# A change to a kernel

A Trainium2 kernel in raw Bass. Each change is traced through the code before it is run; then its result is given, and at the end why.

## The inputs

From the reference program:

~~~python
D_MODEL = 1024
BATCH = 1
SEQ = 256
DEPTH = 2
N_A_LAYERS = DEPTH // 2
N_B_LAYERS = DEPTH - N_A_LAYERS
CHUNK = 128
A_EXPAND = 2
A_WIDTH = A_EXPAND * D_MODEL
A_GROUPS = 16
A_GROUP_DIM = A_WIDTH // A_GROUPS
HEAD_DIM = 64
N_Q_HEADS = D_MODEL // HEAD_DIM
N_KV_HEADS = max(1, N_Q_HEADS // 8)
Q_PER_KV = N_Q_HEADS // N_KV_HEADS
B_WIDTH = N_Q_HEADS * HEAD_DIM
KV_WIDTH = N_KV_HEADS * HEAD_DIM
WINDOW = 128
ROPE_THETA = 10000.0
EPS = 1e-5
N_MIXERS = 2
N_RET_LAYERS = (DEPTH + 1) // 2
N_MLA_LAYERS = DEPTH // 2
DN_ALPHA = (2.0 * DEPTH) ** 0.25
DN_BETA = (8.0 * DEPTH) ** -0.25
LN_EPS = 1e-5
ROPE_BASE = 10000.0
RET_HEADS = 4
RET_DK = D_MODEL // RET_HEADS
RET_DV = 2 * RET_DK
RET_HK = RET_HEADS * RET_DK
RET_HV = RET_HEADS * RET_DV
RET_IN = 2 * RET_HK + 2 * RET_HV
RET_CHUNK = 128
MLA_HEADS = 8
MLA_NOPE = 128
MLA_ROPE = 64
MLA_VDIM = 128
MLA_Q_RANK = 384
MLA_KV_RANK = 256
MLA_IN = MLA_Q_RANK + MLA_KV_RANK + MLA_ROPE
MLA_QBLOCK = 128
PEER_HEADS = 8
def setup_inputs(seed=0):
    out = dict(first_inputs(seed))
    for name, value in second_inputs(seed + 1).items():
        if name != "x":
            out[name + "_2"] = value
    return out
def setup_inputs(seed=0):
    import zlib
    import numpy as np
    out = dict(_drawn_inputs(seed))
    spreads = {}
    factors = {'a_norm_g': 5.345,
     'a_ln_g': 8.0,
     'a_ln_b': 8.0,
     'a_bs': 8.0,
     'kv_norm_g': 8.0,
     'b_kv': 4.573,
     'b_norm_g': 8.0,
     'b_bq': 8.0,
     'b_sinks': 3.894,
     'ret_gn_g_2': 8.0,
     'ret_gn_b_2': 8.0,
     'mla_q_norm_2': 8.0,
     'mla_kv_norm_2': 8.0,
     'peer_u_2': 2.94}
    for name, (base, spread) in spreads.items():
        noise = np.random.default_rng([zlib.crc32(name.encode()), seed]).standard_normal(out[name].shape)
        drawn = base * np.exp(spread * noise) if base else spread * noise
        out[name] = __import__('jax').numpy.asarray(drawn.astype(out[name].dtype))
    for name, factor in factors.items():
        out[name] = (out[name] * factor).astype(out[name].dtype)
    return out
~~~

## The kernel

This version passes the check below. Parts that the changes do not touch are left out, as marked.

~~~python
from contextlib import ExitStack
import numpy as np
import concourse.bass as bass
from concourse import mybir
P = 128
T = 256
NB = T // P
D = 1024
DC = D // P
W_A = 2048
RING = 2
SPLIT = 4
GATED = 28
GROUPS = T // 4
EPS = 1e-5
ALPHA = 4.0 ** 0.25
HEADS_B, KVH, DH = 16, 2, 64
RET_H, RET_DK, RET_DV = 4, 256, 512
MLA_H, Q_RANK, KV_RANK, ROPE = 8, 384, 256, 64
PK_H, NKEYS, TOPK = 8, 128, 16
NEG = -1.0e30
LOWEST = -3.0e38
SLAB_STAGES = [
# ... lines 24 to 30 left out
UNITS = {"b": 12, "m": 8}
PV_AFTER = {"b": [1, 3, 7, 11], "m": [1, 3, 5, 7]}
AHEAD = 3
def attention_order(name):
    n, out, values = UNITS[name], [], 0
    for k in range(min(AHEAD, n)):
        out.append(("s", k))
    for k in range(n):
        out.append(("t", k))
        while values < len(PV_AFTER[name]) and (PV_AFTER[name][values] < k or k == n - 1):
            out.append(("v", values))
            values += 1
        if k + AHEAD < n:
            out.append(("s", k + AHEAD))
    return out
def attention_stages(name):
    return [(f"{name}_{kind}{k}", 1) for kind, k in attention_order(name)]
X_STAGES = [
    ("a_tr", 4), ("a_sv", 8), ("b_tr", 4), ("b_ktr", 1), ("b_qtr", 4),
    *attention_stages("b"),
    ("r_tr", 4), ("r_s", 4), ("r_y", 8), ("r_yt", 8),
    ("p_tr0", 4), ("p_s0", 8), ("p_kt0", 2), ("p_w0", 64), ("p_y0", 4), ("p_yr0", 4),
    ("m_tr", 4), ("m_ct", 3), ("m_krt", 1), ("m_qr", 2), ("m_qn", 4), ("m_kv", 8), ("m_qrt", 2),
    *attention_stages("m"),
    ("p_tr1", 4), ("p_s1", 8), ("p_kt1", 2), ("p_w1", 64), ("p_y1", 4), ("p_yr1", 4),
]
def first_index(stages):
    at, out = 0, {}
    for name, n in stages:
        out[name] = at
        at += n
    return out, at
SLAB0, N_SLABS = first_index(SLAB_STAGES)
X0, _ = first_index(X_STAGES)
SLABS = dict(SLAB_STAGES)
XTILES = dict(X_STAGES)
def gives_tile(name, n):
    return name not in ("v0", "v1", "m_q", "m_kv") and (name not in ("a_out", "r_out") or n % 2 == 1)
def tiles_before(slab):
    return sum(1 for name, count in SLAB_STAGES for n in range(count)
               if gives_tile(name, n) and SLAB0[name] + n < slab and (SLAB0[name] + n) % 4 == slab % 4)
COLS = [("a_g", 8), ("kv_g", 8), ("b_g", 8), ("gn_g", 16), ("gn_b", 16), ("m_qg", 3), ("m_kvg", 2), ("invf", 1)]
ROWS = [("ln_g", 2048), ("ln_b", 2048), ("bs", 2048), ("bq", 1024), ("bkv", 256), ("sinks", 16),
        ("decay", 8), ("invf_row", 32), ("fin_g", 1024),
        ("mix0", 2048), ("ffn0", 2048), ("mix1", 2048), ("ffn1", 2048)]
COL0, N_COLS = first_index(COLS)
ROW0, N_ROWS = first_index(ROWS)
ROWN = dict(ROWS)
def build(nc, h_kept, slabs, x_in, cols_in, rows_in, ws_in, keys_in, pos_row, pos_col, rope_in, diff_in, out):
    f32, u32, i32 = mybir.dt.float32, mybir.dt.uint32, mybir.dt.int32
    f32r = mybir.dt.float32r
    ALU, ACT, AX = mybir.AluOpType, mybir.ActivationFunctionType, mybir.AxisListType
    ctx = ExitStack()
    with ctx:
        def sb(name, shape, dt=f32):
            return ctx.enter_context(nc.sbuf_tensor(name, shape, dt))
        made = {}
        def sem(name):
            if name not in made:
                made[name] = ctx.enter_context(nc.semaphore(name))
            return made[name]
        def twin(name, shape, dt, other):
            return nc.alloc_sbuf_tensor_at(name, shape, dt, offset=other)
        def here():
            return (nc.sbuf_base + 31) // 32 * 32
        big_at = here()
        big = sb("big", [P, NKEYS * T])
        ring = [sb(f"ring{i}", [P, 2048]) for i in range(RING)]
        w_hi = sb("w_hi", [P, SPLIT, 1024], f32r)
        w_lo = sb("w_lo", [P, SPLIT, 1024], f32r)
# ... lines 101 to 105 left out
        ident = sb("ident", [P, P])
# ... lines 107 to 118 left out
        G = [ctx.enter_context(nc.psum_tensor(f"G{i}", [P, 512], f32)) for i in range(4)]
        X = [ctx.enter_context(nc.psum_tensor(f"X{i}", [P, 512], f32)) for i in range(4)]
        def shaped(a, shape):
            if len(shape) == 1:
                return a
            names = "abcd"[:len(shape)]
            return a.rearrange(f"p ({' '.join(names)}) -> p {' '.join(names)}",
                               **dict(zip(names[1:], shape[1:])))
        def area(off, *shape):
            return shaped(big[:, off:off + int(np.prod(shape))], shape)
        def area_r(name, off, *shape):
            return shaped(twin(name, [P, int(np.prod(shape))], f32r, big_at + 4 * off)[:, :], shape)
        def col(name, i):
            return cols[:, COL0[name] + i:COL0[name] + i + 1]
        def bc(ap, axis, n):
            shape = list(ap.shape)
            shape.insert(axis, n)
            return ap.unsqueeze(axis).broadcast_to(shape)
# ... lines 137 to 169 left out
        TMP = area(25344, 1280)
# ... lines 171 to 174 left out
        R_D = area(13312, RET_H, 512)
# ... lines 176 to 195 left out
        M_qrT = area(7936, 4, T)
        M_kn = area(8960, MLA_H, T)
        M_v = area(11008, NB, MLA_H * P)
        M_s = area(13056, 16, T)
        M_pT = area(17152, MLA_H, 2, T)
        M_oTh = area_r("M_oTh", 21248, DC, T)
        M_oTl = area_r("M_oTl", 25856, DC, T)
        M_tmp = area(23296, 1280)
        K_q = area(0, 16, T)
        K_s = area(22528, NB, 16, NKEYS)
        K_cand = area(26624, PK_H, 256)
        K_eq = area(28672, PK_H, TOPK, TOPK)
        keysT = area(28672, 16, NKEYS)
        K_top = area(30720, 16, TOPK)
        K_iu = area(30976, 16, TOPK).bitcast(u32)
        K_if = area(31232, 16, TOPK)
        K_ts = area(31488, PK_H, TOPK)
        K_pu = area(31616, PK_H, TOPK).bitcast(u32)
        K_au = area(31744, PK_H, TOPK).bitcast(u32)
        K_af = area(31872, PK_H, TOPK)
        K_sum = mx[:, 0:PK_H]
        K_yT = area(0, DC, T)
        K_ungated = big[:, GATED * 512:]
        assert GATED * 512 <= 22528 and GROUPS == 2 * 32 and GATED + 32 <= 64
        picks = picksT[:, :, :].rearrange("p a t -> p (a t)").rearrange("p (b a k) -> p b a k", b=NB, a=3)
        units = {"b": [(B_s0[:, 4 * i:4 * i + 4, :], 4 * i) for i in range(4)]
                      + [(B_s1[:, 2 * i:2 * i + 2, :], 16 + 2 * i) for i in range(8)],
                 "m": [(M_s[:, 2 * i:2 * i + 2, :], 2 * i) for i in range(MLA_H)]}
        slab_loaded = [[sem(f"slab_loaded{i}_{half}") for half in range(2)] for i in range(RING)]
        hi_ready = sem("hi_ready")
        split_ready = sem("split_ready")
        half_done = sem("half_done")
        g_free = [sem(f"g_free{i}") for i in range(4)]
        x_full = sem("x_full")
        x_free = [sem(f"x_free{i}") for i in range(4)]
        dve_step, act_step, pool_step = sem("dve_step"), sem("act_step"), sem("pool_step")
        block = ctx.enter_context(nc.Block())
        def fours(eng, n):
            if n % 4 or n < 8:
                for j in range(n):
                    yield j, j
            else:
                with eng.Fori(0, n // 4) as it:
                    for j in range(4):
                        yield j, it * 4 + j
        def at(n, size):
            return bass.ds(n * size, size) if not isinstance(n, int) else slice(n * size, (n + 1) * size)
        def flat(ap):
            names = "abcd"[:len(ap.shape) - 1]
            return ap.rearrange(f"p {' '.join(names)} -> p ({' '.join(names)})")
        def x_tile(eng, stage, i):
            x = X0[stage] + i
            eng.wait_ge(x_full, x + 1)
            return X[x % 4], x_free[x % 4]
        def x_read(eng, stage, i=None):
            tiles = range(max(0, XTILES[stage] - 4), XTILES[stage]) if i is None else [i]
            for k in tiles:
                x = X0[stage] + k
                eng.wait_ge(x_free[x % 4], x // 4 + 1)
        def g_tile(eng, stage, j, n):
            s = SLAB0[stage] + j
            eng.wait_ge(half_done, n * 2 + 2 * (SLAB0[stage] + 1))
            return G[s % 4], g_free[s % 4]
        def g_read(eng, stage):
            for n in range(max(0, SLABS[stage] - 4), SLABS[stage]):
                if gives_tile(stage, n):
                    s = SLAB0[stage] + n
                    eng.wait_ge(g_free[s % 4], tiles_before(s) + 1)
# ... lines 264 to 269 left out
            def load(slot, half, slab):
                cols1024 = slice(half * 1024, (half + 1) * 1024)
                sp.dma_start(ring[slot][:, cols1024], slab[:, cols1024]).then_inc(slab_loaded[slot][half], 16)
# ... lines 273 to 288 left out
        def _(pe):
            def rounds(n):
                if n % 4 or n < 8:
                    for j in range(n):
                        yield j % 4, j // 4
                else:
                    with pe.Fori(0, n // 4) as it:
                        for j in range(4):
                            yield j, it
            def half_ready(s, r, half):
                pe.wait_ge(split_ready, r * 8 + (2 * s + half + 1))
                return 2 * (s % 2) + half
            def bank_free(s, r):
                before = tiles_before(s)
                if before or not isinstance(r, int) or r:
                    pe.wait_ge(g_free[s % 4], r + before)
            def triple(out, stationary, moving, start, stop):
                (a_hi, a_lo), (b_hi, b_lo) = stationary, moving
                nc.tensor.matmul(out, a_hi, b_hi, start=start, stop=False, skip_group_check=True)
                nc.tensor.matmul(out, a_hi, b_lo, start=False, stop=False, skip_group_check=True)
                return nc.tensor.matmul(out, a_lo, b_hi, start=False, stop=stop, skip_group_check=True)
# ... lines 310 to 329 left out
            def project(stage, src, k, rows, pairs=False, count=None, ready=None):
                s0, n = SLAB0[stage], SLABS[stage] if count is None else count
                if tiles_before(s0 + 3) == 0:
                    for j in range(4):
                        project_slab(s0 + j, 0, src, k, rows, None)
                    s0, n = s0 + 4, n - 4
                for j, r in rounds(n):
                    project_slab(s0 + j, r, src, k, rows, j % 2 if pairs else None, ready)
            def project_rows(stage, src, k):
                project(stage, src, k, True)
            def project_cols(stage, src, k):
                project(stage, src, k, False)
            def x_begin(stage, i):
                x = X0[stage] + i
                if x >= 4:
                    pe.wait_ge(x_free[x % 4], x // 4)
                return X[x % 4]
            def transpose_rows(stage, src, chunks=DC, tiles=None):
                for i in range(XTILES[stage]) if tiles is None else tiles:
                    tile = x_begin(stage, i)
                    for a in range(min(2, chunks - 2 * i)):
                        for b in range(NB):
                            c = 2 * i + a
                            last = nc.tensor.transpose(tile[:, a * T + b * P:a * T + (b + 1) * P],
                                                       src[:, b, c * P:(c + 1) * P], ident[:, :])
                    last.then_inc(x_full, 1)
            def transpose_blocks(stage, src, ready):
                tiles = [x_begin(stage, i) for i in range(4)]
                for b in range(NB):
                    pe.wait_ge(sem(ready), b + 1)
                    for c in range(DC):
                        o = c % 2 * T + b * P
                        last = nc.tensor.transpose(tiles[c // 2][:, o:o + P], src[:, b, c * P:(c + 1) * P], ident[:, :])
                        if b == NB - 1 and c % 2:
                            last.then_inc(x_full, 1)
            def attention(name, scores, transposes, values):
                for kind, k in attention_order(name):
# ... lines 367 to 378 left out
                    else:
                        for to, src in transposes(k):
                            last = nc.tensor.transpose(tile[:, to:to + P], src, ident[:, :])
                    last.then_inc(x_full, 1)
            hT = (hT_hi, hT_lo)
            cT = (M_cTh, M_cTl)
# ... lines 385 to 391 left out
            for i in range(8):
                tile = x_begin("a_sv", i)
                for a in range(2):
                    for b in range(NB):
                        g = 2 * i + a
                        last = nc.tensor.matmul(tile[:, a * T + b * P:a * T + (b + 1) * P],
                                                A_v[:, b, g * P:(g + 1) * P], A_ws[:, g, :], start=True, stop=True)
                last.then_inc(x_full, 1)
            project_cols("a_g", hT, DC)
            project("a_out", (A_yh, A_yl), DC, True, pairs=True, ready=sem("a_y_ready"))
# ... lines 402 to 408 left out
            for g in range(KVH):
                for b in range(NB):
                    last = nc.tensor.transpose(tile[:, g * T + b * P:g * T + (b + 1) * P],
                                               B_kdup[:, b, g, :, :].rearrange("p a d -> p (a d)"), ident[:, :])
            last.then_inc(x_full, 1)
            pe.wait_ge(sem("q_rotated"), 4)
            transpose_rows("b_qtr", B_q)
# ... lines 416 to 420 left out
            def b_scores(k, tile):
                heads, queries, keys = ((range(4 * k, 4 * k + 4), slice(0, P), P) if k < 4 else
                                        (range(2 * k - 8, 2 * k - 6), slice(P, T), T))
                for a, hd in enumerate(heads):
                    last = nc.tensor.matmul(tile[:, a * keys:(a + 1) * keys], B_qT[:, hd // 2, queries],
                                            kT[hd % 2][:, hd // 8, 0:keys], start=True, stop=True)
                return last
            def b_transposes(k):
                if k < 4:
                    return [(a * P, B_s0[:, 4 * k + a, :]) for a in range(4)]
                return [(a * T + c * P, B_s1[:, 2 * (k - 4) + a, c * P:(c + 1) * P]) for a in range(2) for c in range(2)]
            def v_of(b, hd):
                return B_vz[:, b, hd // 8, 64:192] if hd % 2 == 0 else B_vz[:, b, hd // 8, 0:128]
            def b_values(k, tile):
                b, i = k // 2, k % 2
                for a in range(4):
                    parts = [(2 * (4 * i + a) + e, kc) for e in range(2) for kc in range(b + 1)]
                    for n, (hd, kc) in enumerate(parts):
                        probs = B_pT0[:, hd, :] if b == 0 else B_pT1[:, hd, kc, :]
                        last = nc.tensor.matmul(tile[:, a * P:(a + 1) * P], v_of(kc, hd), probs,
                                                start=(n == 0), stop=(n == len(parts) - 1))
                return last
# ... lines 443 to 450 left out
            for hd in range(RET_H):
                tile = x_begin("r_s", hd)
                for m in range(NB):
                    for c in range(2):
                        last = nc.tensor.matmul(tile[:, m * T:(m + 1) * T], R_qk[:, 8 + 2 * hd + c, m * P:(m + 1) * P],
                                                R_qk[:, 2 * hd + c, :], start=(c == 0), stop=(c == 1))
                last.then_inc(x_full, 1)
            g_read(pe, "r_v")
            for i in range(8):
# ... lines 460 to 463 left out
                for m in range(NB):
                    last = nc.tensor.matmul(tile[:, :], R_s[:, hd, m, b * P:(b + 1) * P],
                                            R_v[:, m, hd * RET_DV:(hd + 1) * RET_DV], start=(m == 0), stop=(m == 1))
                last.then_inc(x_full, 1)
            project("r_g", hT, DC, False, count=4)
            pe.wait_ge(sem("r_yn_ready"), 1)
# ... lines 470 to 473 left out
            def experts(l):
# ... lines 475 to 479 left out
                for i in range(8):
                    tile = x_begin(f"p_s{l}", i)
                    for a in range(4):
                        hc = 4 * (i % 4) + a
                        last = nc.tensor.matmul(tile[:, a * P:(a + 1) * P], K_q[:, hc, (i // 4) * P:(i // 4 + 1) * P],
                                                keysT[:, hc, :], start=True, stop=True)
                    last.then_inc(x_full, 1)
                project(f"u{l}", hT, DC, False, count=GATED)
                for b in range(NB):
                    pe.wait_ge(sem(f"picks{l}"), b + 1)
                    tile = x_begin(f"p_kt{l}", b)
                    for a in range(3):
                        last = nc.tensor.transpose(tile[:, a * P:(a + 1) * P], picks[:, b, a, :], ident[:, :])
                    last.then_inc(x_full, 1)
                s0, w0 = SLAB0[f"u{l}"] + GATED, X0[f"p_w{l}"]
                with pe.Fori(0, 8) as it:
                    for j in range(4):
                        project_slab(s0 + j, it, hT, DC, False, None)
                        for g in range(2):
                            x = w0 + 2 * j + g
                            pe.wait_ge(x_free[x % 4], it * 2 + x // 4)
                            pe.wait_ge(sem(f"hot1_{l}"), it * 8 + (2 * j + g + 1))
                            pe.wait_ge(sem(f"hot2_{l}"), it * 8 + (2 * j + g + 1))
                            for q in range(4):
                                last = nc.tensor.matmul(X[x % 4][:, q * P:(q + 1) * P], hot[:, 1, g, q, :],
                                                        hot[:, 0, g, q, :], start=True, stop=True)
                            last.then_inc(x_full, 1)
                for n in range(GATED + 32, 64):
                    project_slab(SLAB0[f"u{l}"] + n, 0, hT, DC, False, None)
                s0, y0 = SLAB0[f"v{l}"], X0[f"p_y{l}"]
                for i in range(4):
                    pe.wait_ge(x_free[(y0 + i) % 4], (y0 + i) // 4)
                def v_slab(j, r, first, final):
                    for a in range(2):
                        q = half_ready(s0 + j, r, a)
                        pe.wait_ge(sem(f"gated_split{l}"), r * 8 + (2 * j + a + 1))
                        act = [x[:, (2 * j + a) % 4, :] for x in hT]
                        for c in range(DC):
                            w = [x[:, q, c * P:(c + 1) * P] for x in (w_hi, w_lo)]
                            last = triple(X[(y0 + c // 2) % 4][:, (c % 2) * T:(c % 2 + 1) * T], w, act,
                                          first and a == 0 and c % 2 == 0, final and a == 1)
                            if final and a == 1 and c % 2:
                                last.then_inc(x_full, 1)
                        if not (final and a == 1):
                            last.then_inc(half_done, 1)
                for j in range(4):
                    v_slab(j, 0, j == 0, False)
                with pe.Fori(1, 15) as it:
                    for j in range(4):
                        v_slab(j, it, False, False)
                for j in range(4):
                    v_slab(j, 15, False, j == 3)
                pe.wait_ge(x_full, y0 + 4)
                pe.sem_inc(half_done, 1)
                x_read(pe, f"p_y{l}")
                for i in range(4):
                    tile = x_begin(f"p_yr{l}", i)
                    for a in range(4):
                        c = 4 * (i % 2) + a
                        last = nc.tensor.transpose(tile[:, a * P:(a + 1) * P],
                                                   K_yT[:, c, (i // 2) * P:(i // 2 + 1) * P], ident[:, :])
                    last.then_inc(x_full, 1)
            experts(0)
            transpose_blocks("m_tr", h, "h_ffn0")
            x_read(pe, "m_tr")
            project_rows("m_in", hT, DC)
            pe.wait_ge(sem("cn_ready"), 1)
            transpose_rows("m_ct", M_cn, 5)
            pe.wait_ge(sem("kr_rotated"), 1)
            tile = x_begin("m_krt", 0)
            for b in range(NB):
                last = nc.tensor.transpose(tile[:, b * P:(b + 1) * P],
                                           M_kr[:, b, :, :].rearrange("p a d -> p (a d)"), ident[:, :])
            last.then_inc(x_full, 1)
            x_read(pe, "m_ct")
            def half_used(stage, i):
                pe.wait_ge(x_full, X0[stage] + i + 1)
                pe.sem_inc(half_done, 1)
            for j in range(SLABS["m_q"]):
                for half in range(2):
                    q = half_ready(SLAB0["m_q"] + j, 0, half)
                    stage, i = ("m_qr", half) if j == 0 else ("m_qn", 2 * (j - 1) + half)
                    tile = x_begin(stage, i)
                    for c in range(3):
                        for a in range(2):
                            o = tile[:, a * T:(a + 1) * T]
                            if j == 0:
                                last = triple(o, [x[:, c, a * P:(a + 1) * P] for x in cT],
                                              [x[:, q, c * T:(c + 1) * T] for x in (w_hi, w_lo)],
                                              c == 0 and a == 0, c == 2)
                            else:
                                last = triple(o, [x[:, q, c * T + a * P:c * T + (a + 1) * P] for x in (w_hi, w_lo)],
                                              [x[:, c, :] for x in cT], c == 0 and a == 0, c == 2)
                    last.then_inc(x_full, 1)
                    half_used(stage, i)
            for j in range(SLABS["m_kv"]):
                for half in range(2):
                    q = half_ready(SLAB0["m_kv"] + j, 0, half)
                    for a in range(2):
                        i = 4 * j + 2 * half + a
                        tile = x_begin("m_kv", i)
                        for c in range(2):
# ... lines 582 to 585 left out
                            for b in range(NB):
                                last = triple(tile[:, T + b * P:T + (b + 1) * P],
                                              [x[:, 3 + c, b * P:(b + 1) * P] for x in cT], v_w, False, c == 1)
                        last.then_inc(x_full, 1)
                    half_used("m_kv", i)
            pe.wait_ge(sem("mq_rotated"), 2)
# ... lines 592 to 598 left out
            def m_scores(hd, tile):
                for b in range(NB):
                    o = tile[:, b * T:(b + 1) * T]
                    nc.tensor.matmul(o, M_qn[:, hd, b * P:(b + 1) * P], M_kn[:, hd, :], start=True, stop=False)
                    last = nc.tensor.matmul(o, M_qrT[:, hd // 2, b * P:(b + 1) * P], krT[hd % 2], start=False, stop=True)
                return last
            def m_transposes(hd):
                return [(kc * T + b * P, M_s[:, 2 * hd + b, kc * P:(kc + 1) * P]) for kc in range(2) for b in range(NB)]
            def m_values(i, tile):
                for a in range(2):
                    hd = 2 * i + a
                    for kc in range(2):
                        last = nc.tensor.matmul(tile[:, a * T:(a + 1) * T], M_v[:, kc, hd * P:(hd + 1) * P],
                                                M_pT[:, hd, kc, :], start=(kc == 0), stop=(kc == 1))
                return last
# ... lines 614 to 619 left out
        def _(act):
            def row(dst, name, loaded="rows_loaded", a=0, n=None):
                n = ROWN[name] if n is None else n
                src = rows_in[0:1, ROW0[name] + a:ROW0[name] + a + n]
                act.dma_start(dst, src.broadcast_to([P, n])).then_inc(sem(loaded), 16)
            def norm_weights(name):
                row(lnw[:, 0, :], name, "lnw_loaded", 0, D)
                row(lnw[:, 1, :], name, "lnw_loaded", D, D)
# ... lines 628 to 641 left out
            def split(s, r=0):
                j = s % 2
                for half in range(2):
                    act.wait_ge(slab_loaded[j][half], r * 32 + 16 * (s // 2 + 1))
                    n = 2 * s + half - SPLIT
                    if n >= 0:
                        act.wait_ge(half_done, r * 8 + (n + 1))
                    nc.scalar.activation(w_hi[:, 2 * j + half, :], ring[j][:, half * 1024:(half + 1) * 1024],
                                         ACT.Copy).then_inc(hi_ready, 1)
            def slabs_of(stage, first=0, count=None):
                count = SLABS[stage] if count is None else count
                s0 = SLAB0[stage] + first
# ... lines 654 to 658 left out
                else:
                    with act.Fori(0, count // 4) as it:
                        for j in range(4):
                            yield j, it * 4 + (first + j)
                            split(s0 + j + RING, it)
            def only_split(stage, first=0, count=None):
                for _ in slabs_of(stage, first, count):
                    pass
            def root(name, n):
                act.wait_ge(sem(f"var_{name}"), 1)
                nc.scalar.activation(rstd[:, 0:n], rstd[:, 0:n], ACT.Sqrt).then_inc(sem(f"std_{name}"), 1)
            def round_T(stage, to, scale=None, tiles=4):
                for i in range(tiles):
                    tile, _ = x_tile(act, stage, i)
                    for dst, g in zip(to, scale or [None]):
                        if g is None:
                            last = nc.scalar.activation(flat(dst[:, 2 * i:2 * i + 2, :]), tile[:, :], ACT.Copy)
                            continue
                        for a in range(min(2, dst.shape[1] - 2 * i)):
                            last = nc.scalar.activation(dst[:, 2 * i + a, :], tile[:, a * T:(a + 1) * T], ACT.Copy,
                                                        scale=col(g, 2 * i + a))
                    last.then_inc(sem(f"rounded_{stage}"), 1)
            def take_T(stage, dst, tiles=(0, 2)):
                for i in tiles:
                    tile, free = x_tile(act, stage, i)
                    nc.scalar.activation(flat(dst[:, 2 * i:2 * i + 2, :]), tile[:, :], ACT.Copy).then_inc(free, 1)
            def take_cols(stage, dst, func=ACT.Copy, every=1, first=0, count=None):
                for j, n in slabs_of(stage, first, count):
                    if j % every == 0:
                        tile, free = g_tile(act, stage, (first + j) % 4, n)
                        nc.scalar.activation(flat(dst)[:, at(n, 512)], tile[:, :], func).then_inc(free, 1)
            def take_rows(stage, dst, every=1):
                for j, n in slabs_of(stage):
                    if j % every == 0:
                        tile, free = g_tile(act, stage, j, n)
                        nc.scalar.activation(dst[:, :, at(n, 256)], tile[:, :].rearrange("p (b n) -> p b n", b=NB),
                                             ACT.Copy).then_inc(free, 1)
# ... lines 696 to 771 left out
            def experts(l):
                act.wait_ge(sem(f"h_mix{l}"), NB)
                act.dma_start(flat(keysT), keys_in[l]).then_inc(sem(f"keys_loaded{l}"), 16)
                act.dma_start(h_kept.rearrange("(b p) d -> p b d", p=P), h[:, :, :]).then_inc(sem(f"h_kept{l}"), 16)
                round_T(f"p_tr{l}", [hT_hi])
                take_cols(f"pq{l}", K_q)
                for i in range(8):
                    tile, free = x_tile(act, f"p_s{l}", i)
                    nc.scalar.activation(flat(K_s[:, i // 4, 4 * (i % 4):4 * (i % 4) + 4, :]), tile[:, :],
                                         ACT.Copy).then_inc(free, 1)
                def gelus(first, count):
                    for j, n in slabs_of(f"u{l}", first, count):
                        tile, free = g_tile(act, f"u{l}", j, n)
                        nc.scalar.activation(big[:, at(n, 512)], tile[:, :], ACT.Gelu).then_inc(free, 1)
                gelus(0, 12)
                for b, slabs_until in enumerate((24, GATED)):
                    act.wait_ge(sem(f"top{l}"), b + 1)
                    nc.scalar.activation(picks[:, b, 2, :], picks[:, b, 2, :], ACT.Exp).then_inc(sem(f"gates{l}"), 1)
                    gelus(12 if b == 0 else 24, slabs_until - (12 if b == 0 else 24))
                x_read(act, f"p_kt{l}")
                act.wait_ge(sem(f"h_kept{l}"), 16)
                w0 = X0[f"p_w{l}"]
                def hot1(g, group):
                    act.wait_ge(x_full, group + (w0 - 1))
                    for q in range(3):
                        last = nc.scalar.activation(hot[:, 0, g, q, :], iota[:, :], ACT.Abs,
                                                    bias=picksT[:, 0, bass.ds(group * 4 + q, 1)], scale=-1.0)
                    last.then_inc(sem(f"distance{l}"), 1)
                    act.wait_ge(sem(f"distance{l}"), group + 1)
                    nc.scalar.activation(hot[:, 0, g, 0:3, :], hot[:, 0, g, 0:3, :], ACT.Relu, bias=1.0,
                                         scale=-1.0).then_inc(sem(f"hot1_{l}"), 1)
                def gelu_in_place(j, n):
                    tile, _ = g_tile(act, f"u{l}", j, n)
                    nc.scalar.activation(tile[:, :], tile[:, :], ACT.Gelu).then_inc(sem(f"gelu{l}"), 1)
                s0 = SLAB0[f"u{l}"] + GATED
                with act.Fori(0, 8) as it:
                    for j in range(4):
                        hot1(0, it * 8 + 2 * j)
                        hot1(1, it * 8 + (2 * j + 1))
                        gelu_in_place(j, it * 4 + (GATED + j))
                        split(s0 + j + RING, it)
                act.wait_ge(x_full, w0 + GROUPS)
                act.dma_start(h[:, :, :], h_kept.rearrange("(b p) d -> p b d", p=P)).then_inc(sem(f"h_back{l}"), 16)
                for n in range(GATED + 32, 64):
                    gelu_in_place(n % 4, n)
                    split(SLAB0[f"u{l}"] + n + RING)
                only_split(f"v{l}", 0, 60)
                only_split(f"v{l}", 60, 4)
                take_T(f"p_y{l}", K_yT)
                norm_weights(f"ffn{l}")
                root(f"ffn{l}", 2)
            experts(0)
            round_T("m_tr", [hT_hi])
            norm_weights("mix1")
            take_rows("m_in", M_c)
            root("cn", 4)
            round_T("m_ct", [M_cTh], ["m_qg"], 3)
            tile, free = x_tile(act, "m_krt", 0)
            act.wait_ge(sem("pads_zero"), 5)
            nc.scalar.activation(M_krTe[0:64, :], tile[0:64, 0:T], ACT.Copy)
            nc.scalar.activation(M_krTo[64:128, :], tile[64:128, 0:T], ACT.Copy).then_inc(free, 1)
            split(SLAB0["m_q"] + RING)
            for i in range(4):
                tile, free = x_tile(act, "m_qn", i)
                nc.scalar.activation(flat(M_qn)[:, 512 * i:512 * (i + 1)], tile[:, :], ACT.Copy).then_inc(free, 1)
                if i % 2:
                    split(SLAB0["m_kv"] + i // 2)
            for i in range(MLA_H):
                tile, free = x_tile(act, "m_kv", i)
                nc.scalar.activation(M_kn[:, i, :], tile[:, 0:T], ACT.Copy)
                nc.scalar.activation(M_v[:, :, i * P:(i + 1) * P], tile[:, T:].rearrange("p (b n) -> p b n", b=NB),
# ... lines 843 to 850 left out
        def _(dve):
            taken = [0]
            def link(ins):
                taken[0] += 1
                ins.then_inc(dve_step, 1)
                dve.wait_ge(dve_step, taken[0])
            V = nc.vector
# ... lines 858 to 883 left out
            def layer_norm(name, count, gathered):
                def centre():
                    dve.wait_ge(sem("lnw_loaded"), 16 * count)
                    for b in range(NB):
                        last = V.scalar_tensor_tensor(h[:, b, :], h[:, b, :], mv[:, b, 0:1], lnw[:, 0, :],
                                                      ALU.subtract, ALU.mult)
                    link(last)
                stats(name, [h[:, b, :] for b in range(NB)], True, gathered, centre)
                for b in range(NB):
                    V.scalar_tensor_tensor(h[:, b, :], h[:, b, :], rstd[:, b:b + 1], lnw[:, 1, :], ALU.mult,
                                           ALU.add).then_inc(sem(f"h_{name}"), 1)
                dve.wait_ge(sem(f"h_{name}"), NB)
            def normed(name, dst, src):
                for b in range(NB):
                    V.tensor_scalar(dst[:, b, :], src[:, b, :], rstd[:, b:b + 1], None, ALU.mult).then_inc(sem(name), 1)
# ... lines 899 to 911 left out
            def split(hi, lo, x):
                link(V.tensor_copy(hi, x))
                return V.tensor_tensor(lo, x, hi, ALU.subtract)
            def take_T(stage, dst, tiles=(1, 3)):
                for i in tiles:
                    tile, free = x_tile(dve, stage, i)
                    V.tensor_copy(flat(dst[:, 2 * i:2 * i + 2, :]), tile[:, :]).then_inc(free, 1)
            def rotate(x, n, table, tmp, done):
                t = [tmp[:, q * (NB * n * 32):(q + 1) * (NB * n * 32)].rearrange("p (b n f) -> p b n f", b=NB, n=n)
                     for q in range(4)]
                x1, x2 = x[:, :, :, 0:32], x[:, :, :, 32:64]
                cos, sin = bc(table[:, :, 0, :], 2, n), bc(table[:, :, 1, :], 2, n)
                V.tensor_tensor(t[0], x1, cos, ALU.mult)
                V.tensor_tensor(t[1], x2, sin, ALU.mult)
                V.tensor_tensor(t[2], x2, cos, ALU.mult)
                link(V.tensor_tensor(t[3], x1, sin, ALU.mult))
                V.tensor_tensor(x1, t[0], t[1], ALU.subtract)
                V.tensor_tensor(x2, t[2], t[3], ALU.add).then_inc(done, 1)
            def attention(name, sinks, prepare, take_values):
                def maximum(k):
                    s, row = units[name][k]
                    m = slice(row, row + s.shape[1])
                    link(V.tensor_reduce(mx[:, m], prepare(k), AX.X, ALU.max))
                    if sinks:
                        head = row % 16
                        sink = B_sink[:, head:head + s.shape[1]]
                        link(V.tensor_tensor(mx[:, m], mx[:, m], sink, ALU.max))
                        V.tensor_tensor(esink[:, m], sink, mx[:, m], ALU.subtract)
                    scale = 1.0 if sinks else float(P + ROPE) ** -0.5
                    V.tensor_scalar(negm[:, m], mx[:, m], -scale, None, ALU.mult).then_inc(sem(f"max_{name}"), 1)
                def normalize(k):
                    s, row = units[name][k]
                    m = slice(row, row + s.shape[1])
                    if sinks:
                        dve.wait_ge(sem(f"exp_{name}"), k + 1)
                        link(V.tensor_tensor(rsum[:, m], rsum[:, m], esink[:, m], ALU.add))
                    else:
                        x_read(dve, f"{name}_s{k}")
                    link(V.reciprocal(rden[:, m], rsum[:, m]))
                    for u in range(s.shape[1]):
                        last = V.tensor_scalar(s[:, u, :], s[:, u, :], rden[:, row + u:row + u + 1], None, ALU.mult)
                    last.then_inc(sem(f"p_{name}"), 1)
# ... lines 954 to 1074 left out
            def b_masked(k):
                s, _ = units["b"][k]
                n, keys = s.shape[1:]
                tile, free = x_tile(dve, f"b_s{k}", 0)
                V.scalar_tensor_tensor(s, tile[:, :].rearrange("p (a k) -> p a k", a=n), DH ** -0.5,
                                       bc(B_mask[:, T - keys:], 1, n), ALU.mult, ALU.add).then_inc(free, 1)
                x_read(dve, f"b_s{k}")
                return s
            def b_gated(k):
                b, i = k // 2, k % 2
                tile, free = x_tile(dve, f"b_v{k}", 0)
                V.tensor_tensor(B_yT[:, 4 * i:4 * i + 4, b * P:(b + 1) * P], tile[:, :].rearrange("p (a t) -> p a t", a=4),
                                B_gT[:, 4 * i:4 * i + 4, b * P:(b + 1) * P], ALU.mult).then_inc(free, 1)
                x_read(dve, f"b_v{k}")
                split(*[x[:, 4 * i:4 * i + 4, b * P:(b + 1) * P] for x in (B_yh, B_yl, B_yT)]
                      ).then_inc(sem("b_y_ready"), 1)
# ... lines 1091 to 1094 left out
            dve.wait_ge(sem("lnw_loaded"), 16)
# ... lines 1096 to 1156 left out
            def experts(l):
# ... lines 1158 to 1200 left out
                def hot2(g, group):
                    dve.wait_ge(x_full, group + (w0 - 1))
                    V.tensor_scalar(hot[:, 0, g, 3, :], iota[:, :], picksT[:, 0, bass.ds(group * 4 + 3, 1)], None,
                                    ALU.is_equal)
                    for q in range(4):
                        t = bass.ds(group * 4 + q, 1)
                        last = V.tensor_scalar(hot[:, 1, g, q, :], iota[:, :], picksT[:, 1, t], picksT[:, 2, t],
                                               ALU.is_equal, ALU.mult)
                    last.then_inc(sem(f"hot2_{l}"), 1)
                def times_gelu(j, n, r):
                    s = SLAB0[f"u{l}"] + GATED + j
                    dve.wait_ge(sem(f"gelu{l}"), n + (1 - GATED))
                    V.tensor_tensor(big[:, at(n, 512)], G[s % 4][:, :], big[:, at(n, 512)], ALU.mult
                                    ).then_inc(g_free[s % 4], 1)
                    dve.wait_ge(g_free[s % 4], r + (tiles_before(s) + 1))
                def times_gates(j, g, it):
                    x = w0 + 2 * j + g
                    dve.wait_ge(x_full, it * 8 + (x + 1))
                    t = bass.ds(it * 32 + 4 * (2 * j + g), 4)
                    V.tensor_tensor(experts_by_token[:, :, t], X[x % 4][:, :].rearrange("p (q i) -> p i q", q=4),
                                    experts_by_token[:, :, t], ALU.mult).then_inc(x_free[x % 4], 1)
                with dve.Fori(0, 8) as it:
                    for j in range(4):
                        for g in range(2):
                            hot2(g, it * 8 + (2 * j + g))
                        for g in range(2):
                            x = w0 + 2 * j + g - 2
                            dve.wait_ge(x_free[x % 4], it * 2 + (x // 4 + 1))
                        times_gelu(j, it * 4 + (GATED + j), it)
                        for g in range(2):
                            times_gates(j, g, it)
                x_read(dve, f"p_w{l}")
                for j in range(64 - GATED - 32):
                    times_gelu(j, GATED + 32 + j, 8)
                s0 = SLAB0[f"v{l}"]
                def gated(j, key):
                    x = big[:, at(key, T)]
                    V.tensor_copy(hT_hi[:, j, :], x).then_inc(sem(f"gated_hi{l}"), 1)
                    dve.wait_ge(sem(f"gated_hi{l}"), key + 1)
                    V.tensor_tensor(hT_lo[:, j, :], x, hT_hi[:, j, :], ALU.subtract).then_inc(sem(f"gated_split{l}"), 1)
                for j in range(4):
                    gated(j, j)
                with dve.Fori(1, 32) as it:
                    for j in range(4):
                        dve.wait_ge(half_done, it * 4 + (2 * s0 + j - 3))
                        gated(j, it * 4 + j)
                take_T(f"p_y{l}", K_yT)
                dve.wait_ge(sem(f"h_back{l}"), 16)
                for i in range(4):
                    tile, free = x_tile(dve, f"p_yr{l}", i)
                    part = h[:, i // 2, (i % 2) * 512:(i % 2 + 1) * 512]
                    V.scalar_tensor_tensor(part, part, ALPHA, tile[:, :], ALU.mult, ALU.add).then_inc(free, 1)
                    x_read(dve, f"p_yr{l}", i)
                    last = V.bn_stats(st[:, i, :], part)
                link(last)
                layer_norm(f"ffn{l}", 5 if l == 0 else 9, 2)
            experts(0)
            rest_T("m_tr", [hT])
            g_read(dve, "m_in")
            latents = [M_c[:, b, a:z] for a, z in ((0, Q_RANK), (Q_RANK, Q_RANK + KV_RANK)) for b in range(NB)]
            stats("cn", latents, False)
            for i, (a, z) in enumerate(((0, Q_RANK), (Q_RANK, Q_RANK + KV_RANK))):
                for b in range(NB):
                    last = V.tensor_scalar(M_cn[:, b, a:z], M_c[:, b, a:z], rstd[:, 2 * i + b:2 * i + b + 1], None,
                                           ALU.mult)
            last.then_inc(sem("cn_ready"), 1)
            kr = M_c[:, :, 640:704].unsqueeze(2)
            rotate(kr, 1, rope_row, M_tmp, sem("kr_rot"))
            dve.wait_ge(sem("kr_rot"), 1)
            for a in range(2):
                last = V.tensor_copy(M_kr[:, :, a, :], M_c[:, :, 640:704])
            last.then_inc(sem("kr_rotated"), 1)
            rest_T("m_ct", [(M_cTh, M_cTl)], ["m_qg"], 3)
            for i in range(2):
                tile, free = x_tile(dve, "m_qr", i)
                link(V.tensor_copy(M_qr[:, :, i * 256:(i + 1) * 256], tile[:, :].rearrange("p (b n) -> p b n", b=NB)))
                dve.sem_inc(free, 1)
                rotate(M_qr[:, :, i * 256:(i + 1) * 256].rearrange("p b (n d) -> p b n d", n=4), 4, rope_row, M_tmp,
                       sem("mq_rotated"))
                dve.wait_ge(sem("mq_rotated"), i + 1)
            take_T("m_qrt", M_qrT, (0, 1))
            def m_rest(i):
                tile, free = x_tile(dve, f"m_v{i}", 0)
                dve.wait_ge(sem("rounded_m"), i + 1)
                two = slice(2 * i, 2 * i + 2)
                V.tensor_tensor(flat(M_oTl[:, two, :]), tile[:, :], flat(M_oTh[:, two, :]), ALU.subtract).then_inc(free, 1)
            def m_unit(k):
                tile, _ = x_tile(dve, f"m_s{k}", 0)
                return tile[:, :].rearrange("p (b k) -> p b k", b=NB)
            attention("m", False, m_unit, m_rest)
# ... lines 1291 to 1294 left out
        def _(pool):
            taken = [0]
            def link(ins):
                taken[0] += 1
                ins.then_inc(pool_step, 1)
                pool.wait_ge(pool_step, taken[0])
            Q = nc.gpsimd
# ... lines 1302 to 1305 left out
            Q.tensor_copy(iota[:, :], iota_i[:, :]).then_inc(sem("ident_ready"), 1)
            def split(first, last):
                def one(s, r):
                    j = s % 2
                    for half in range(2):
                        pool.wait_ge(hi_ready, r * 8 + (2 * s + half + 1))
                        Q.tensor_tensor(w_lo[:, 2 * j + half, :], ring[j][:, half * 1024:(half + 1) * 1024],
                                        w_hi[:, 2 * j + half, :], ALU.subtract).then_inc(split_ready, 1)
                n = (last - first) // 4
                if n > 1:
                    with pool.Fori(0, n) as it:
                        for j in range(4):
                            one(first + j, it)
                    first += 4 * n
                for s in range(first, last):
                    one(s, 0)
# ... lines 1322 to 1344 left out
def kernel(**inputs):
# ... lines 1346 to 1349 left out
    def halves(s):
        n, _, k, width = s.shape
        out = np.zeros((n, P, 2, 1024), f32)
        kh = (k + 1) // 2
        out[:, :, 0, :kh * width] = s[:, :, :kh].reshape(n, P, -1)
        out[:, :, 1, :(k - kh) * width] = s[:, :, kh:].reshape(n, P, -1)
        return out.reshape(n, P, 2048)
    def slabs_of(w):
        k, n = w.shape
        chunks = min(DC, k // P)
        s = w.reshape(k // (P * chunks), chunks, P, n // 256, 256).transpose(3, 0, 2, 1, 4)
        return halves(s.reshape(-1, P, chunks, 256))
    def packed(w, blocks):
        k, n = w.shape
        s = w.reshape(k // P, P, n // (512 * blocks), 2, blocks, 256).transpose(2, 1, 3, 4, 0, 5)
        out = np.zeros((s.shape[0], P, 2, 1024), f32)
        out[:, :, :, :blocks * k // P * 256] = s.reshape(s.shape[0], P, 2, -1)
        return out.reshape(-1, P, 2048)
# ... lines 1368 to 1372 left out
    def u_slabs(l):
        return slabs_of(a["peer_u_2"][l].T)
    def v_slabs(l):
        return a["peer_v_2"][l].reshape(64, 2, P, D).transpose(0, 2, 1, 3).reshape(64, P, 2048)
# ... lines 1377 to 1398 left out
    def inv_freq(dh):
        return (np.float32(10000.0) ** (-np.arange(0, dh, 2, dtype=f32) / np.float32(dh))).astype(f32)
# ... lines 1401 to 1405 left out
    def columns(v):
        return v.reshape(-1, P).T
# ... lines 1408 to 1410 left out
    def pair(w, b, l):
        return np.concatenate([a[w][l], a[b][l]])
# ... lines 1413 to 1434 left out
    args = [nc.dram_tensor(k, v.shape, mybir.dt.from_np(v.dtype), kind="ExternalInput").ap() for k, v in arrays.items()]
    out = nc.dram_tensor("out", (T, D), mybir.dt.float32, kind="ExternalOutput").ap()
    h_kept = nc.dram_tensor("h_kept", (T, D), mybir.dt.float32, kind="Internal").ap()
# ... lines 1438 to 1441 left out
~~~

## The check

Each version is built for the chip and then run in the instruction-level simulator with its race detector on. The run must end, and the outputs must be finite and agree with the reference within bounds. A version can fail by a data race, a semaphore race, a deadlock, NaN or inf, wrong values, a read of memory that it has not written, or a refusal by the build. The simulator fills memory that was never written with NaN and refuses most reads of bytes that still belong to an earlier tile.

## Change 1, to the kernel above

~~~diff
--- before.py
+++ after.py
@@ -49,10 +49,10 @@
     ("a_tr", 4), ("a_sv", 8), ("b_tr", 4), ("b_ktr", 1), ("b_qtr", 4),
     *attention_stages("b"),
     ("r_tr", 4), ("r_s", 4), ("r_y", 8), ("r_yt", 8),
-    ("p_tr0", 4), ("p_s0", 8), ("p_kt0", 2), ("p_w0", 64), ("p_y0", 4), ("p_yr0", 4),
+    ("p_tr0", 4), ("p_s0", 8), ("p_kt0", 2), ("p_w0", 64), ("p_y0", 4),
     ("m_tr", 4), ("m_ct", 3), ("m_krt", 1), ("m_qr", 2), ("m_qn", 4), ("m_kv", 8), ("m_qrt", 2),
     *attention_stages("m"),
-    ("p_tr1", 4), ("p_s1", 8), ("p_kt1", 2), ("p_w1", 64), ("p_y1", 4), ("p_yr1", 4),
+    ("p_tr1", 4), ("p_s1", 8), ("p_kt1", 2), ("p_w1", 64), ("p_y1", 4),
 ]
 def first_index(stages):
     at, out = 0, {}
@@ -214,7 +214,6 @@
         K_au = area(31744, PK_H, TOPK).bitcast(u32)
         K_af = area(31872, PK_H, TOPK)
         K_sum = mx[:, 0:PK_H]
-        K_yT = area(0, DC, T)
         K_ungated = big[:, GATED * 512:]
         assert GATED * 512 <= 22528 and GROUPS == 2 * 32 and GATED + 32 <= 64
         picks = picksT[:, :, :].rearrange("p a t -> p (a t)").rearrange("p (b a k) -> p b a k", b=NB, a=3)
@@ -513,12 +512,12 @@
                     for a in range(2):
                         q = half_ready(s0 + j, r, a)
                         pe.wait_ge(sem(f"gated_split{l}"), r * 8 + (2 * j + a + 1))
-                        act = [x[:, (2 * j + a) % 4, :] for x in hT]
-                        for c in range(DC):
-                            w = [x[:, q, c * P:(c + 1) * P] for x in (w_hi, w_lo)]
-                            last = triple(X[(y0 + c // 2) % 4][:, (c % 2) * T:(c % 2 + 1) * T], w, act,
-                                          first and a == 0 and c % 2 == 0, final and a == 1)
-                            if final and a == 1 and c % 2:
+                        for i in range(4):
+                            b, d = i // 2, i % 2
+                            act = [x[:, (2 * j + a) % 4, b * P:(b + 1) * P] for x in hT]
+                            w = [x[:, q, d * 512:(d + 1) * 512] for x in (w_hi, w_lo)]
+                            last = triple(X[(y0 + i) % 4][:, :], act, w, first and a == 0, final and a == 1)
+                            if final and a == 1:
                                 last.then_inc(x_full, 1)
                         if not (final and a == 1):
                             last.then_inc(half_done, 1)
@@ -531,14 +530,6 @@
                     v_slab(j, 15, False, j == 3)
                 pe.wait_ge(x_full, y0 + 4)
                 pe.sem_inc(half_done, 1)
-                x_read(pe, f"p_y{l}")
-                for i in range(4):
-                    tile = x_begin(f"p_yr{l}", i)
-                    for a in range(4):
-                        c = 4 * (i % 2) + a
-                        last = nc.tensor.transpose(tile[:, a * P:(a + 1) * P],
-                                                   K_yT[:, c, (i // 2) * P:(i // 2 + 1) * P], ident[:, :])
-                    last.then_inc(x_full, 1)
             experts(0)
             transpose_blocks("m_tr", h, "h_ffn0")
             x_read(pe, "m_tr")
@@ -817,7 +808,7 @@
                     split(SLAB0[f"u{l}"] + n + RING)
                 only_split(f"v{l}", 0, 60)
                 only_split(f"v{l}", 60, 4)
-                take_T(f"p_y{l}", K_yT)
+                act.wait_ge(sem(f"gated_split{l}"), NKEYS)
                 norm_weights(f"ffn{l}")
                 root(f"ffn{l}", 2)
             experts(0)
@@ -1244,13 +1235,12 @@
                     for j in range(4):
                         dve.wait_ge(half_done, it * 4 + (2 * s0 + j - 3))
                         gated(j, it * 4 + j)
-                take_T(f"p_y{l}", K_yT)
                 dve.wait_ge(sem(f"h_back{l}"), 16)
                 for i in range(4):
-                    tile, free = x_tile(dve, f"p_yr{l}", i)
+                    tile, free = x_tile(dve, f"p_y{l}", i)
                     part = h[:, i // 2, (i % 2) * 512:(i % 2 + 1) * 512]
                     V.scalar_tensor_tensor(part, part, ALPHA, tile[:, :], ALU.mult, ALU.add).then_inc(free, 1)
-                    x_read(dve, f"p_yr{l}", i)
+                    x_read(dve, f"p_y{l}", i)
                     last = V.bn_stats(st[:, i, :], part)
                 link(last)
                 layer_norm(f"ffn{l}", 5 if l == 0 else 9, 2)
~~~

### Trace

**Step 1. Hunks in order.**
- `X_STAGES`: drops `p_yr0` and `p_yr1`, 4 entries each. This shifts every later `X0` and so the `x_full` and `x_free` numbers.
- `K_yT`: removes the view of `big` at columns 0..2047.
- `v_slab`: stationary becomes a 128-token slice of `hT_hi`/`hT_lo`, and moving becomes 512 columns of `w_hi`/`w_lo`. The output is a whole X bank, four per half.
- PE tail: removes `x_read` of `p_y` and four tiles of transposes.
- ACT: `take_T` becomes a wait on `gated_split{l}` for `NKEYS`.
- DVE: removes its `take_T`. The residual add now reads `p_y` directly.

**Step 2. Tile numbers.** The prologue stages hold 4+8+4+1+4 = 21 tiles. Attention b adds 12+12+4 = 28, giving 49. The `r_` stages add 24, giving 73. Then `p_tr0` reaches 77, `p_s0` 85 and `p_kt0` 87, so w0 = 87 and y0 = 151. The tiles of `p_y0` are 151..154, in banks 3, 0, 1, 2. `m_tr` begins at 155 instead of 159, so its bank, 3, is unchanged. After the second removal nothing printed follows. The printed waits all derive from `X0`, so the shift of 4 moves each wait by 4 on `x_full` and by 1 on `x_free`.

**Step 3. Is each `p_y` tile filled and freed exactly once?** In the final half `if final and a == 1: last.then_inc(x_full, 1)` fires for i = 0..3, four increments as before. `x_full` reaches 152, 153, 154, 155. `pe.wait_ge(x_full, y0 + 4)` asks for 155 and is met. Frees used to be tiles 0 and 2 on ACT, 1 and 3 on DVE; now DVE frees all four. Bank 3 goes from 37 to 38 with tile 151, and `x_begin` for tile 155 waits 155//4 = 38. Bank 0 with tile 152 reaches 39, and tile 156 waits 39. The counts close.

**Step 4. Does the product have the right orientation?** `v_slabs` puts one key's 128 experts on partitions and D on the free axis, with the two keys as the two halves. `gated` copies `big[:, at(key, T)]`, experts by tokens, into slot key % 4. A matmul gives stationary transposed times moving, as the Trainium skill's TensorE page states. The output is therefore [128 tokens, 512 features], summed over experts. Tile i holds b = i//2 and d = i%2, while the add uses `h[:, i // 2, (i % 2) * 512:(i % 2 + 1) * 512]`. The layouts agree. For slab 0, half a = 1 takes slot 1; for j = 3, a = 1 takes slot 7 % 4 = 3, which is the slot for its key.

**Step 5. Accumulation flags.** The old code packed two chunks in a bank and started only at even c. Now each bank holds one group of 512 fp32 columns, exactly 2 KiB. Start is true for j = 0, a = 0 at r = 0, once for each i; inside `triple` only the first matmul carries it. For a = 1 and later slabs start is false, including trips 1..14 and r = 15. Stop appears at j = 3, a = 1 of r = 15. A start cannot clear another group, since the four banks are distinct. All 128 keys sum into each bank, with the same three hi/lo terms as before.

**Step 6. Operand legality.** Stationary is 128 columns, moving is 512 columns, both f32r, contraction 128. 512 columns is within the limit of one bank. The operands remain the existing SBUF buffers, with contiguous slices and fp32 PSUM output. No dtype mix is introduced.

**Step 7. Could `hT` or weight slots be overwritten early?** The half still ends with `last.then_inc(half_done, 1)`, now on i = 3's last matmul. The PE page says matmuls complete in program order, so all reads of that half precede it. On trip it = 1, j = 0, DVE waits `half_done` for 4 + 2*s0 - 3 = 2*s0 + 1, the first v half. On it = 31, j = 3 it waits 2*s0 + 124, releasing slot 3 for key 127. ACT's `split` uses the same counter with lag 4. The final increment comes after the wait for all four outputs.

**Step 8. Does the ACT wait terminate, and what does it cover?** `gated` runs 4 times outside and 31*4 = 124 times inside, giving 128 = `NKEYS`. DVE needs only `half_done` to progress, and the splits behind those halves are issued on ACT before this wait. No circle forms.

The next ACT action is the DMA of `lnw`. The declaration of `lnw` is in omitted lines, so a possible overlay is not visible. The wait proves that the last DVE read of `big`, in the subtract for key 127, is finished. That protects any overlay on `big`, which PE no longer reads. For l = 0, if the partly omitted `slabs_of` splits `RING` ahead in its short branch as in its loop, the final split also waits for `half_done` to cover every v half. For l = 1 the new wait does not prove that PE has finished its last reads of `hT` and `w`. This matters only if `lnw` shares those buffers, which no printed line shows.

**Step 9. Earlier readers of `lnw`.** `experts` begins on ACT with `act.wait_ge(sem(f"h_mix{l}"), NB)`, set by the mix norm's last `lnw` reads. The later weight load is ordered after them. DVE's consumption waits `lnw_loaded` for 16*5 and 16*9, and `norm_weights` still makes two loads.

**Step 10. DVE residual path.** DVE waits `h_back{l}` for 16 before touching `h`. For each tile it waits `x_full`, reads one PSUM operand with one SBUF operand, and frees. `x_read(dve, f"p_y{l}", i)` then waits for the free increment, for tile 151 the value 38, before `bn_stats` reads `part`. While DVE reads bank 3, PE may be writing bank 0 for i = 1; the PSUM page says different banks do not collide. Bank 3 is not written again until `m_tr`, behind `x_begin`.

**Step 11. Waits lost with removed blocks.** PE's `x_read` protected its reads of `K_yT`, and those reads are gone. ACT loses two `x_full` waits. Its next writes to `hT_hi` come through `round_T("m_tr")`, which waits for tiles PE fills after `h_ffn0`, and DVE reaches that only after all four `p_y` tiles. `M_c` in `big` is written later still. Nothing printed still reads `K_yT` or names `p_yr`.

**Step 12. Weighing.** Counts, banks, flags and layout all close. The riskiest new access is the `lnw` load, released earlier relative to PE. `act.wait_ge(sem(f"gated_split{l}"), NKEYS)` closes it against DVE and `big`; the unseen placement of `lnw` is the residual doubt. The forecast is that the version passes.

Verdict before the run: it passes the check (chance of passing: 89 in 100).

### Result

The version passed the check. It also gave the right result on a Trainium2 chip.

## Why change 1 passed

A near version failed with a data race:

~~~text
RaceCondition: Single-core race (core 0)
WRITE(big) without proper synchronization with prior op READ(big) which is DVE instruction #2495, but this WRITE is only synchronized with DVE instructions through #2493. The current op is SDMA packets on HWDGE queue of Activation (qActDynamicHW) engines 0,1,2,3,4,5,6,7,8,9,10,11,12,13,14,15 (#29 on engine 0).
Prior Instruction I-13281 : DVE TensorTensor wait:S[gated_hi1]>=R[DVE_tmp_13278] out=[dt.float32r@hT_lo_set:[[2048, 128], [1, 256]]] in=[dt.float32@big_set:R[DVE_tmp_13276][[32768, 128], [1, 256]], dt.float32r@hT_hi_set:[[2048, 128], [1, 256]]] op=AluOpType.subtract  update:S[gated_split1]++1
[cut]
~~~

From that version to this one:

~~~diff
--- before.py
+++ after.py
@@ -809,4 +809,5 @@
                 only_split(f"v{l}", 0, 60)
                 only_split(f"v{l}", 60, 4)
+                act.wait_ge(sem(f"gated_split{l}"), NKEYS)
                 norm_weights(f"ffn{l}")
                 root(f"ffn{l}", 2)
~~~

The easiest break was dropping ACT's `take_T(f"p_y{l}", K_yT)`. Its `x_tile` waits held back the next DMAs until PE had filled output tiles, which needed every activation half and therefore every DVE `gated` call. After the change, `act.wait_ge(sem(f"gated_split{l}"), NKEYS)` does that work. DVE makes 4 + 31*4 = 128 increments, each attached to the subtract that last reads the key's columns of `big`, so 128 means all those reads are done.

Without that line, the Activation-queue DMA wrote `big` while synchronized with DVE only through #2493. The DVE subtract #2495, with `update:S[gated_split1]++1`, was still unordered. The DMA is likely a row load of `norm_weights(f"ffn{l}")`, the next call; the message names `big`, not the destination view, and not the key. The printed `split` waits on `half_done` with a lag of four halves, so for l = 1 issuing the last splits alone does not cover the last reads.

The deciding rule comes from code and message: a DMA that reuses bytes must be ordered after their last reader, here by a wait on the increments attached to it. The near version on a chip: not run. The output itself stays right because tokens are now stationary and each bank holds one 512-column group, matching the slice of `h` that is added.

The trace in hindsight. The forecast was right. Step 8 decided it: 4 + 31*4 = 128 and the wait covers the last DVE read of `big`. One phrase there is false: "DVE needs only `half_done` to progress". `gated` also waits on `gated_hi{l}` for key + 1, which DVE's own preceding copy raises, so no circle follows. The other numbers recount correctly: y0 = 151, bank 3 reaches 38, DVE waits run from 2*s0 + 1 to 2*s0 + 124. Steps 8 and 12 left open the placement of `lnw`, which is not printed, and step 8 also the omitted part of `slabs_of`. The near version's message shows an Activation-queue write into `big`, likely the `lnw` load. The pass and the chip run show no harm from PE's unfinished reads of `hT`.

To carry over. When a removed evacuation also delayed a later DMA into a reused buffer, check that a remaining wait reaches the full count of increments attached to that buffer's last reader.
